# A change to a kernel

A Trainium2 kernel in Tile for eight cores. Each change is traced through the code before it is run; then its result is given, and at the end why.

## The inputs

From the reference program:

~~~python
D_MODEL = 1024
BATCH = 1
SEQ = 256
DEPTH = 1
CHUNK = 64
Q_BLOCK = 2 * CHUNK
HEAD_DIM = 64
CONV_CH = 256
CONV_W = 3
SB_HEADS = 6
FOX_HEADS = 6
SB_DIM = SB_HEADS * HEAD_DIM
FOX_DIM = FOX_HEADS * HEAD_DIM
D_MIX = CONV_CH + SB_DIM + FOX_DIM
D_IN = 3 * CONV_CH + 3 * SB_DIM + 3 * FOX_DIM + FOX_HEADS
N_MOD = 6
N_EXPERTS = 32
TOP_K = 4
D_EXPERT = D_MODEL
SWIGLU_ALPHA = 1.702
SWIGLU_LIMIT = 7.0
EPS = 1e-6
kernel_name = 'hybrid_conv_stickbreak_fox_moe_adaln'
_drawn_inputs = setup_float32
def setup_float32(seed: int = 0) -> dict:
    key = jax.random.key(0)
    ks = jax.random.split(key, 24)
    nrm = jax.random.normal
    f32 = jnp.float32
    L, D, E = DEPTH, D_MODEL, N_EXPERTS
    return {
        'x': nrm(ks[0], (BATCH, SEQ, D), f32),
        'c': nrm(ks[1], (BATCH, D), f32),
        'norm1_g': 1.0 + 0.05 * nrm(ks[2], (L, D), f32),
        'w_ada': 0.5 * D ** -0.5 * nrm(ks[3], (L, D, N_MOD * D), f32),
        'b_ada': 0.02 * nrm(ks[4], (L, N_MOD * D), f32),
        'w_in': D ** -0.5 * nrm(ks[5], (L, D, D_IN), f32),
        'conv_w': CONV_W ** -0.5 * nrm(ks[6], (L, CONV_W, CONV_CH), f32),
        'sb_q_g': 1.0 + 0.05 * nrm(ks[7], (L, HEAD_DIM), f32),
        'sb_k_g': 1.0 + 0.05 * nrm(ks[8], (L, HEAD_DIM), f32),
        'fox_q_g': 1.0 + 0.05 * nrm(ks[9], (L, HEAD_DIM), f32),
        'fox_k_g': 1.0 + 0.05 * nrm(ks[10], (L, HEAD_DIM), f32),
        'fox_f_b': 2.0 + 0.5 * nrm(ks[11], (L, FOX_HEADS), f32),
        'out_norm_g': 1.0 + 0.05 * nrm(ks[12], (L, D_MIX), f32),
        'w_out': D_MIX ** -0.5 * nrm(ks[13], (L, D_MIX, D), f32),
        'norm2_g': 1.0 + 0.05 * nrm(ks[14], (L, D), f32),
        'router_w': D ** -0.5 * nrm(ks[15], (L, D, E), f32),
        'router_b': 0.01 * nrm(ks[16], (L, E), f32),
        'w_mlp1': D ** -0.5 * nrm(ks[17], (L, E, D, 2 * D_EXPERT), f32),
        'b_mlp1': 0.01 * nrm(ks[18], (L, E, 2 * D_EXPERT), f32),
        'w_mlp2': D_EXPERT ** -0.5 * nrm(ks[19], (L, E, D_EXPERT, D), f32),
        'b_mlp2': 0.01 * nrm(ks[20], (L, E, D), f32),
    }
def setup_float32(seed=0):
    import zlib
    import numpy as np
    out = dict(_drawn_inputs(seed))
    spreads = {}
    factors = {'sb_q_g': 5.896,
     'sb_k_g': 6.644,
     'fox_q_g': 6.262,
     'fox_k_g': 5.046,
     'router_b': 3.484,
     'b_mlp1': 28.214,
     'b_mlp2': 34.867}
    for name, (base, spread) in spreads.items():
        noise = np.random.default_rng([zlib.crc32(name.encode()), seed]).standard_normal(out[name].shape)
        drawn = base * np.exp(spread * noise) if base else spread * noise
        out[name] = __import__('jax').numpy.asarray(drawn.astype(out[name].dtype))
    for name, factor in factors.items():
        out[name] = (out[name] * factor).astype(out[name].dtype)
    return out
def setup_inputs():
    return {k: jnp.asarray(v).astype(jnp.bfloat16) for k, v in setup_float32(0).items()}
~~~

## The kernel

This version passes the check below.

~~~python
from concourse import mybir
import concourse.bass as bass
from concourse import dve_ops
BF = mybir.dt.bfloat16
F32 = mybir.dt.float32
AF = mybir.ActivationFunctionType
OP = mybir.AluOpType
AX = mybir.AxisListType
def input_shard_spec():
    a = ("core_a", "core_b", "hbm")
    return {
        "w_mlp1": (None, a, None, None),
        "w_mlp2": (None, a, None, None),
        "b_mlp1": (None, a, None),
        "b_mlp2": (None, a, None),
        "w_out": (None, None, a),
        "w_ada": (None, None, a),
        "b_ada": (None, a),
        "router_w": (None, a, None),
    }
def kernel(tc, ins, outs):
    with tc.sbuf_pool(name="sb", bufs=1) as sb, tc.psum_pool(name="ps", bufs=1) as pp:
        with tc.manual_schedule(engines={mybir.EngineType.Pool}):
            _body(tc, ins, outs, sb, pp)
def _body(tc, ins, outs, sb, pp):
    nc = tc.nc
    PE, ACT, DVE, POOL, SP = nc.tensor, nc.scalar, nc.vector, nc.gpsimd, nc.sync
    pid = nc.partition_id()
    seq = [0]
    def T(shape, dt=BF, name=None, tag=None, bufs=None):
        seq[0] += 1
        kw = {}
        if tag is not None:
            kw["tag"] = tag
        if bufs is not None:
            kw["bufs"] = bufs
        return sb.tile(shape, dt, name=name or f"t{seq[0]}", **kw)
    def P(bank, dt=F32, name=None):
        seq[0] += 1
        return pp.tile([128, 512 if dt == F32 else 1024], dt, name=name or f"p{seq[0]}", tag=f"b{bank}")
    mm = lambda out, lhsT, rhs, start=False, stop=False: PE.matmul(out, lhsT, rhs, start=start, stop=stop, skip_group_check=True)
    w1, w2 = ins["w_mlp1"][0], ins["w_mlp2"][0]
    ACT.preload_act_table_set("natural_log_exp_and_others")
    ones = T([128, 256], name="ones")
    DVE.memset(ones[:], 1.0)
    ident = T([128, 128], name="ident")
    POOL.affine_select(ident[:], ones[:, 0:128], pattern=[[1, 128]], compare_op=OP.is_equal, fill=0.0, base=0, channel_multiplier=-1)
    flow = []
    def stream(out, in_, depth=4):
        d = SP.dma_start(out=out, in_=in_)
        if len(flow) >= depth:
            tc.add_manual_dep(d.ins, flow[-depth].ins.name, mybir.DependencyInfo(mybir.DependencyClass.Sync, mybir.DependencyReason.DATA), reason="bounded prefetch")
        flow.append(d)
    crow = T([8, 128], name="crow")
    SP.dma_start(out=crow[:], in_=ins["c"][0].rearrange("(k p) -> k p", p=128))
    vr = T([64, 128], name="vr")
    DVE.memset(vr[:], 0.0)
    wav = ins["w_ada"][0].rearrange("(k p) f -> p k f", p=128)
    bar = T([6, 128], name="bar")
    ACT.dma_start(out=bar[:], in_=ins["b_ada"][0].rearrange("(j p) -> j p", p=128))
    x = T([128, 2, 1024], name="x", tag="w2", bufs=8)
    xv = ins["x"][0].rearrange("(b p) d -> p b d", p=128)
    for b in range(2):
        stream(x[:, b, :], xv[:, b, :], 3)
    wada = []
    for h in range(2):
        t = T([128, 4, 768], name=f"wada{h}", tag="w1", bufs=8)
        for g in range(2):
            stream(t[:, 2 * g:2 * g + 2, :], wav[:, 4 * h + 2 * g:4 * h + 2 * g + 2, :], 3)
        wada.append(t)
    wint = T([128, 8, 390], name="win", tag="w1", bufs=8)
    is6 = SP.snap(pid // 6) if hasattr(SP, "snap") else pid // 6
    is7 = SP.snap(pid // 7) if hasattr(SP, "snap") else pid // 7
    wiv = ins["w_in"][0].rearrange("(k p) f -> p k f", p=128)
    offs = []
    for p in range(3):
        off = 768 + 384 * pid + 128 * p - is6 * (3072 - 128 * p) - 256 * is7
        offs.append(nc.s_assert_within(off, 0, 2944, skip_runtime_bounds_check_because="in range for every rank"))
    for h in range(2):
        for p in range(3):
            wd = 134 if p == 2 else 128
            stream(wint[:, 4 * h:4 * h + 4, 128 * p:128 * p + wd], wiv[:, 4 * h:4 * h + 4, bass.ds(offs[p], wd)])
    wo = T([128, 8, 128], name="wo", tag="w2", bufs=8)
    wov = ins["w_out"][0]
    stream(out=wo[0:64, 0:6, :], in_=wov[256:640, :].rearrange("(r p) d -> p r d", p=64))
    stream(out=wo[64:128, 0:6, :], in_=wov[640:1024, :].rearrange("(r p) d -> p r d", p=64))
    stream(out=wo[:, 6:8, :], in_=wov[0:256, :].rearrange("(r p) d -> p r d", p=128))
    identf = T([128, 128], F32, name="identf")
    DVE.tensor_copy(identf[:], ident[:])
    msk = T([128, 384], name="msk")
    DVE.memset(msk[:, 128:256], 1.0)
    for o in (0, 256):
        POOL.affine_select(msk[:, o:o + 128], ones[:, 0:128], pattern=[[1, 128]], compare_op=OP.is_gt, fill=0.0, base=0, channel_multiplier=-1)
    tri = msk[:, 0:128]
    mneg = T([128, 384], name="mneg")
    DVE.tensor_scalar(mneg[:], msk[:], -1e30, None, OP.mult)
    DVE.memset(mneg[:, 128:256], 0.0)
    ntri = T([128, 128], name="ntri")
    negones = T([128, 128], name="negones")
    DVE.memset(negones[:], -1.0)
    POOL.affine_select(ntri[:], negones[:], pattern=[[-1, 128]], compare_op=OP.is_gt, fill=0.0, base=0, channel_multiplier=1)
    trie = T([128, 128], name="trie")
    POOL.affine_select(trie[:], ones[:, 0:128], pattern=[[1, 128]], compare_op=OP.is_ge, fill=0.0, base=0, channel_multiplier=-1)
    blk = T([128, 128], name="blk")
    DVE.memset(blk[:], 0.0)
    DVE.memset(blk[0:64, 0:64], 1.0 / 64)
    DVE.memset(blk[64:128, 64:128], 1.0 / 64)
    iota1 = T([128, 256], name="iota1")
    POOL.iota(iota1[:], pattern=[[1, 256]], base=1, channel_multiplier=0, allow_small_or_imprecise_dtypes=True)
    eps = T([128, 1], F32, name="eps")
    DVE.memset(eps[:], 1e-6)
    onesf = T([128, 128], F32, name="onesf")
    DVE.memset(onesf[:], 1.0)
    POOL.dma_start(out=vr[0:8, :], in_=ins["norm1_g"][0].rearrange("(k p) -> k p", p=128))
    POOL.dma_start(out=vr[8:16, :], in_=ins["norm2_g"][0].rearrange("(k p) -> k p", p=128))
    og = ins["out_norm_g"][0]
    POOL.dma_start(out=vr[16:22, 0:64], in_=og[256:640].rearrange("(r i) -> r i", i=64))
    POOL.dma_start(out=vr[16:22, 64:128], in_=og[640:1024].rearrange("(r i) -> r i", i=64))
    POOL.dma_start(out=vr[22:24, :], in_=og[0:256].rearrange("(r i) -> r i", i=128))
    POOL.dma_start(out=vr[24:30, :], in_=ins["conv_w"][0].rearrange("w (h i) -> (w h) i", i=128))
    for j, n in enumerate(["sb_q_g", "sb_k_g", "fox_q_g", "fox_k_g"]):
        POOL.dma_start(out=vr[30 + j:31 + j, 0:64], in_=ins[n][:, :])
    payf = T([128, 48], F32, name="payf")
    DVE.memset(payf[:, 0:16], 0.0)
    sbuf = [T([128, 2, 256], name=f"st{i}") for i in range(4)]
    for t in sbuf:
        DVE.memset(t[:], 0.0)
    vz = T([128, 4, 128], name="vz")
    DVE.memset(vz[:], 0.0)
    m67 = T([128, 8], F32, name="m67")
    DVE.memset(m67[:], 0.0)
    DVE.memset(m67[:, 6:8], 1.0)
    modall = T([128, 8, 6], F32, name="modall")
    recf = T([128, 8, 48], F32, name="recf")
    rec = T([64, 8, 256], name="rec")
    yall = T([128, 8, 256], name="yall")
    all3 = T([128, 8, 66], F32, name="all3")
    xall = T([128, 8, 256], name="xall")
    rec4 = [T([128, 8, 128], name=f"rec4{b}") for b in range(2)]
    rec5 = [T([128, 8, 128], name=f"rec5{b}") for b in range(2)]
    w1t, w2t = {}, {}
    for e in range(4):
        for q in range(4):
            t = T([128, 8, 512], name=f"w1_{e}_{q}", tag="w1", bufs=8)
            src = w1[e, :, 512 * q:512 * q + 512].rearrange("(k p) f -> p k f", p=128)
            for g in range(4):
                stream(t[:, 2 * g:2 * g + 2, :], src[:, 2 * g:2 * g + 2, :])
            w1t[e, q] = t
        for q in range(4):
            t = T([128, 2, 1024], name=f"w2_{e}_{q}", tag="w2", bufs=8)
            src = w2[e, 256 * q:256 * q + 256, :].rearrange("(k p) f -> p k f", p=128)
            for g in range(2):
                stream(t[:, g, :], src[:, g, :])
            w2t[e, q] = t
    with tc.collective(replica_groups=[list(range(8))], sems=10,
                       shared_outs=[t[:] for t in (modall, recf, rec, yall, all3, xall, *rec4, *rec5)]) as cc:
        def allgather(i, dst, src):
            cc.remote_dma_broadcast_einops(dst[:], src[:], remote_sem=cc.sems[i], repeat="R p f -> S p R f")
            cc.wait_inc(cc.sems[i], 16, acquire=[dst[:]])
        def alltoall(i, dst, src):
            cc.remote_dma_broadcast_einops(dst[:], src[:], remote_sem=cc.sems[i], rearrange="R d S t -> S d R t")
            cc.wait_inc(cc.sems[i], 16, acquire=[dst[:]])
        ctp = P(0, BF)
        PE.transpose(ctp[:, 0:8], crow[:], ident[0:8, 0:8])
        cf = T([128, 8], F32)
        ce = T([128, 8], F32)
        sc = T([128, 8])
        ACT.activation(ce[:], ctp[:, 0:8], AF.Exp, scale=-1.0)
        DVE.tensor_copy(cf[:], ctp[:, 0:8])
        DVE.tensor_scalar(ce[:], ce[:], 1.0, None, OP.add)
        DVE.reciprocal(ce[:], ce[:])
        DVE.tensor_tensor(sc[:], cf[:], ce[:], OP.mult)
        mps = P(1)
        mm(mps[:, 0:6], bar[:], ident[0:6, 0:6], start=True)
        for k in range(8):
            for j in range(6):
                mm(mps[:, j:j + 1], wada[k // 4][:, k % 4, 128 * j:128 * j + 128], sc[:, k:k + 1], stop=(k == 7 and j == 5))
        mine = T([128, 6], F32)
        DVE.tensor_copy(mine[:], mps[:, 0:6])
        allgather(0, modall, mine)
        pay = T([64, 8, 256], name="pay", tag="o0")
        POOL.memset(pay[:, 6:8, :], 0.0)
        fbr = T([1, 8], name="fbr")
        POOL.dma_start(out=fbr[:, 0:6], in_=ins["fox_f_b"][:, :])
        b1r = T([32, 256], name="b1r")
        POOL.dma_start(out=b1r[:], in_=ins["b_mlp1"][0].rearrange("e (h f) -> (e h) f", f=256))
        b2r = T([4, 1024], name="b2r")
        POOL.dma_start(out=b2r[:], in_=ins["b_mlp2"][0])
        rwr = T([128, 32], name="rwr")
        POOL.dma_start(out=rwr[:], in_=ins["router_w"][0])
        rbr = T([1, 32], name="rbr")
        POOL.dma_start(out=rbr[:], in_=ins["router_b"][:, :])
        vtp = P(0, BF)
        PE.transpose(vtp[:, 0:64], vr[:], ident[0:64, 0:64])
        vt = T([128, 64], F32, name="vt")
        DVE.tensor_copy(vt[:], vtp[:, 0:64])
        btp = P(0, BF)
        PE.transpose(btp[:, 0:32], b1r[:, 0:256:2], ident[0:32, 0:32])
        PE.transpose(btp[:, 32:64], b1r[:, 1:256:2], ident[0:32, 0:32])
        bG = T([128, 32], F32, name="bG")
        bL1 = T([128, 32], F32, name="bL1")
        DVE.tensor_scalar(bG[:], btp[:, 0:32], 1.702, None, OP.mult)
        DVE.tensor_scalar(bL1[:], btp[:, 32:64], 1.0, None, OP.add)
        gains = T([64, 2], F32, name="gains")
        DVE.scalar_tensor_tensor(gains[:, 0:1], vt[0:64, 30:31], 0.125, vt[0:64, 31:32], OP.mult, OP.mult)
        DVE.scalar_tensor_tensor(gains[:, 1:2], vt[0:64, 32:33], 0.125, vt[0:64, 33:34], OP.mult, OP.mult)
        junk = T([128, 1024], name="junk", tag="X", bufs=2)
        ssq = T([128, 2], F32)
        for b in range(2):
            ACT.activation(junk[:], x[:, b, :], AF.Square, accum_out=ssq[:, b:b + 1])
        rin = T([128, 2], F32)
        ACT.activation(rin[:], ssq[:], AF.Ln, scale=1.0 / 1024, bias=eps[:])
        ACT.activation(rin[:], rin[:], AF.Exp, scale=-0.5)
        xn = T([128, 2, 1024], name="xn", tag="aT0")
        for b in range(2):
            DVE.tensor_scalar(xn[:, b, :], x[:, b, :], rin[:, b:b + 1], None, OP.mult)
        xtp = [P(2, BF), P(3, BF)]
        for k in range(8):
            for b in range(2):
                PE.transpose(xtp[k // 4][:, (k % 4) * 256 + b * 128:(k % 4) * 256 + b * 128 + 128], xn[:, b, 128 * k:128 * k + 128], ident[:])
        xs = T([128, 2, 128], name="xs")
        DVE.tensor_copy(xs[:], x[:, :, bass.ds(pid * 128, 128)])
        xsp = P(0, BF)
        for b in range(2):
            PE.transpose(xsp[:, b * 128:b * 128 + 128], xs[:, b, :], ident[:])
        xsT = T([128, 256], name="xsT")
        DVE.tensor_copy(xsT[:], xsp[:, 0:256])
        mods = modall[:].rearrange("p r j -> p (r j)")
        A1 = T([128, 8], F32)
        DVE.scalar_tensor_tensor(A1[:], mods[:, 8:16], 1.0, vt[:, 0:8], OP.add, OP.mult)
        hT = T([128, 8, 256], name="hT", tag="aT1")
        for k in range(8):
            src = xtp[k // 4][:, (k % 4) * 256:(k % 4) * 256 + 256]
            if k % 2 == 0:
                ACT.activation(hT[:, k, :], src, AF.Identity, scale=A1[:, k:k + 1], bias=mods[:, k:k + 1])
            else:
                DVE.tensor_scalar(hT[:, k, :], src, A1[:, k:k + 1], mods[:, k:k + 1], OP.mult, OP.add)
        own = T([128, 6], F32, name="own")
        DVE.tensor_copy(own[:], mods.rearrange("p (j s) -> p j s", j=6)[:, :, bass.ds(pid, 1)].rearrange("p j s -> p (j s)"))
        n2 = T([128, 1], F32)
        DVE.tensor_copy(n2[:], vt[:, 8:16][:, bass.ds(pid, 1)])
        A2 = T([128, 1], F32)
        DVE.scalar_tensor_tensor(A2[:], own[:, 4:5], 1.0, n2[:], OP.add, OP.mult)
        wog = T([128, 8, 128], name="wog", tag="wog")
        for r in range(8):
            POOL.tensor_scalar(wog[:, r, :], wo[:, r, :], vt[:, 16 + r:17 + r], None, OP.mult)
        rw = T([128, 32], F32)
        DVE.tensor_copy(rw[:], rwr[:])
        rwa = T([128, 32], F32)
        DVE.tensor_scalar(rwa[:], rw[:], A2[:], None, OP.mult)
        rb8 = T([1, 32], F32)
        DVE.tensor_scalar(rb8[:], rbr[:], 0.125, None, OP.mult)
        sh2b = T([128, 128], F32)
        DVE.tensor_scalar(sh2b[:], onesf[:], own[:, 3:4], None, OP.mult)
        dg2 = T([128, 128], F32)
        DVE.tensor_scalar(dg2[:], identf[:], own[:, 5:6], None, OP.mult)
        pj = [P(4), P(5), P(6)]
        flp = P(7)
        for b in range(2):
            mm(flp[:, 8 * b:8 * b + 6], ones[0:1, 0:128], fbr[:, 0:6], start=(b == 0))
        for k in range(8):
            for b in range(2):
                mm(flp[:, 8 * b:8 * b + 6], hT[:, k, 128 * b:128 * b + 128], wint[:, k, 384:390], stop=False)
            for p in range(3):
                mm(pj[p][:, 0:256], wint[:, k, 128 * p:128 * p + 128], hT[:, k, :], start=(k == 0), stop=(k == 7))
        mm(flp[:, 16:48], sh2b[:], rw[:])
        mm(flp[:, 16:48], onesf[0:1, :], rb8[:], stop=True)
        DVE.tensor_copy(payf[:, 16:48], flp[:, 16:48])
        DVE.tensor_copy(payf[:, 0:16].rearrange("p (b h) -> p b h", b=2)[:, :, 0:6], flp[:, 0:16].rearrange("p (b h) -> p b h", b=2)[:, :, 0:6])
        for p in range(3):
            ACT.activation(pay[:, 2 * p, :], pj[p][0:64, 0:256], AF.Copy)
            DVE.tensor_copy(pay[:, 2 * p + 1, :], pj[p][64:128, 0:256])
        allgather(6, recf, payf)
        alltoall(1, rec, pay)
        aT = [T([128, 8, 256], name=f"aT{i}", tag=f"aT{i}") for i in range(2)]
        for t in aT:
            POOL.memset(t[:], 0.0)
        oh2 = T([128, 4, 1024], name="oh2")
        POOL.memset(oh2[:], 0.0)
        cw = T([128, 3], F32)
        hsel = pid // 7
        DVE.tensor_copy(cw[:], vt[:, 24:30].rearrange("p (w h) -> p w h", h=2)[:, :, bass.ds(hsel, 1)].rearrange("p w h -> p (w h)"))
        m1 = T([128, 1], F32)
        DVE.tensor_copy(m1[:], m67[:, bass.ds(pid, 1)])
        DVE.tensor_scalar(cw[:], cw[:], m1[:], None, OP.mult)
        ccs = T([128, 256], F32, tag="S0")
        ACT.activation(ccs[:], pj[1][:, 0:256], AF.Copy)
        vcv = T([128, 258], F32)
        DVE.memset(vcv[:, 0:2], 0.0)
        DVE.tensor_tensor(vcv[:, 2:258], ccs[:], pj[2][:, 0:256], OP.mult)
        cv = T([128, 256], F32, tag="S1")
        DVE.tensor_scalar(cv[:], vcv[:, 2:258], cw[:, 2:3], None, OP.mult)
        DVE.scalar_tensor_tensor(cv[:], vcv[:, 1:257], cw[:, 1:2], cv[:], OP.mult, OP.add)
        DVE.scalar_tensor_tensor(cv[:], vcv[:, 0:256], cw[:, 0:1], cv[:], OP.mult, OP.add)
        convm = T([128, 256], name="convm")
        DVE.tensor_tensor(convm[:], cv[:], pj[0][:, 0:256], OP.mult)
        csum = T([128, 32], F32, name="csum")
        DVE.tensor_reduce(csum[:], recf[:, :, 16:48].rearrange("p r f -> p f r"), AX.X, OP.add)
        fu = T([128, 2], F32)
        DVE.tensor_scalar(fu[:], recf[:, 5, 0:16].rearrange("p (b h) -> p b h", b=2)[:, :, bass.ds(pid, 1)].rearrange("p b h -> p (b h)"), -1.0, None, OP.mult)
        fa = T([128, 2], F32)
        ACT.activation(fa[:], fu[:], AF.Abs)
        ACT.activation(fa[:], fa[:], AF.Exp, scale=-1.0)
        ACT.activation(fa[:], fa[:], AF.Ln, bias=onesf[:, 0:1])
        DVE.scalar_tensor_tensor(fa[:], fu[:], 0.0, fa[:], OP.max, OP.add)
        fhi = T([128, 2])
        flo = T([128, 2])
        DVE.tensor_copy(fhi[:], fa[:])
        DVE.tensor_tensor(flo[:], fa[:], fhi[:], OP.subtract)
        fhf = T([128, 2], F32)
        flf = T([128, 2], F32)
        DVE.tensor_copy(fhf[:], fhi[:])
        DVE.tensor_copy(flf[:], flo[:])
        fb4 = T([128, 4, 128], name="fb4", tag="S2")
        for b in range(2):
            DVE.tensor_scalar(fb4[:, 2 * b, :], ones[:, 0:128], fhf[:, b:b + 1], None, OP.mult)
            DVE.tensor_scalar(fb4[:, 2 * b + 1, :], ones[:, 0:128], flf[:, b:b + 1], None, OP.mult)
        sq = T([128, 512], name="sq")
        DVE.tensor_tensor(sq[0:64, :], rec[:, 0:2, :].rearrange("p r t -> p (r t)"), rec[:, 0:2, :].rearrange("p r t -> p (r t)"), OP.mult)
        DVE.tensor_tensor(sq[64:128, :], rec[:, 3:5, :].rearrange("p r t -> p (r t)"), rec[:, 3:5, :].rearrange("p r t -> p (r t)"), OP.mult)
        msp = P(0)
        mm(msp[:, :], blk[:], sq[:], start=True, stop=True)
        vtp2 = P(1, BF)
        for i, s in enumerate((2, 5)):
            for b in range(2):
                PE.transpose(vtp2[:, i * 128 + b * 64:i * 128 + b * 64 + 64], rec[:, s, b * 128:b * 128 + 128], ident[0:64, 0:64])
        lnm = T([128, 512], F32)
        ACT.activation(lnm[:], msp[:, :], AF.Ln, bias=eps[:])
        rst = [T([64, 512], F32), T([64, 512], F32)]
        ACT.activation(rst[0][:], lnm[0:64, :], AF.Exp, scale=-0.5)
        ACT.activation(rst[1][:], lnm[64:128, :], AF.Exp, scale=-0.5)
        qk = []
        for i, s in enumerate((0, 3)):
            q = T([64, 256])
            k = T([64, 256])
            DVE.tensor_tensor(k[:], rec[:, s + 1, :], rst[i][:, 256:512], OP.mult)
            DVE.scalar_tensor_tensor(q[:], rec[:, s, :], gains[:, i:i + 1], rst[i][:, 0:256], OP.mult, OP.mult)
            qk.append((q, k))
        for i in range(2):
            DVE.tensor_copy(vz[:, 2 * i:2 * i + 2, 64 * i:64 * i + 64], vtp2[:, i * 128:i * 128 + 128].rearrange("p (b d) -> p b d", b=2))
        q, k = qk[0]
        zp = P(2)
        mm(zp[:, 0:256], k[:, 0:128], q[:], start=True)
        mm(zp[:, 256:384], k[:, 128:256], q[:, 128:256])
        q, k = qk[1]
        fp = P(3)
        mm(fp[:, 0:384], ident[:], mneg[:], start=True)
        mm(fp[:, 0:128], q[:, 0:128], k[:, 0:128])
        mm(fp[:, 128:384], q[:, 128:256], k[:])
        for i in range(2):
            mm(fp[:, 0:128], fb4[:, i, :], trie[:])
            mm(fp[:, 128:256], fb4[:, i, :], trie[:])
            mm(fp[:, 256:384], fb4[:, i, :], ones[:, 0:128])
            mm(fp[:, 256:384], fb4[:, 2 + i, :], trie[:], stop=(i == 1))
        sa = T([128, 384], F32, tag="o1")
        ACT.activation(sa[:], zp[:, 0:384], AF.Abs)
        ACT.activation(sa[:], sa[:], AF.Exp, scale=-1.0)
        ACT.activation(sa[:], sa[:], AF.Ln, bias=onesf[:, 0:1])
        sp = T([128, 384], F32, tag="o2")
        DVE.scalar_tensor_tensor(sp[:], zp[:, 0:384], 0.0, sa[:], OP.max, OP.add)
        spm = T([128, 384])
        DVE.tensor_tensor(spm[:], sp[:], msk[:], OP.mult)
        mm(zp[:, 0:256], ntri[:], spm[:, 0:256])
        mm(zp[:, 128:256], negones[:], spm[:, 256:384])
        mm(zp[:, 256:384], ntri[:], spm[:, 256:384], stop=True)
        nmx = T([128, 2], F32)
        DVE.tensor_reduce(nmx[:, 0:1], fp[:, 0:128], AX.X, OP.max, negate=True)
        DVE.tensor_reduce(nmx[:, 1:2], fp[:, 128:384], AX.X, OP.max, negate=True)
        pr = T([128, 384])
        sm = T([128, 2], F32)
        ACT.activation(pr[:, 0:128], fp[:, 0:128], AF.Exp, bias=nmx[:, 0:1], accum_out=sm[:, 0:1])
        ACT.activation(pr[:, 128:384], fp[:, 128:384], AF.Exp, bias=nmx[:, 1:2], accum_out=sm[:, 1:2])
        DVE.reciprocal(sm[:], sm[:])
        DVE.tensor_scalar(pr[:, 0:128], pr[:, 0:128], sm[:, 0:1], None, OP.mult)
        DVE.tensor_scalar(pr[:, 128:384], pr[:, 128:384], sm[:, 1:2], None, OP.mult)
        lw = T([128, 384], F32, tag="o3")
        DVE.tensor_tensor(lw[:], zp[:, 0:384], sp[:], OP.subtract)
        wt = T([128, 384])
        ACT.activation(wt[:], lw[:], AF.Exp)
        DVE.tensor_tensor(wt[:], wt[:], msk[:], OP.mult)
        prp = P(1, BF)
        PE.transpose(prp[:, 0:128], pr[:, 0:128], ident[:])
        PE.transpose(prp[:, 128:256], pr[:, 128:256], ident[:])
        PE.transpose(prp[:, 256:384], pr[:, 256:384], ident[:])
        prT = T([128, 384])
        DVE.tensor_copy(prT[:], prp[:, 0:384])
        yp = P(0)
        mm(yp[:, 0:256], ident[:], convm[:], start=True)
        mm(yp[:, 0:256], vz[:, 2, :], prT[:, 0:256])
        mm(yp[:, 128:256], vz[:, 3, :], prT[:, 256:384])
        mm(yp[:, 0:256], vz[:, 0, :], wt[:, 0:256])
        mm(yp[:, 128:256], vz[:, 1, :], wt[:, 256:384], stop=True)
        ysq = T([128, 256], tag="S3")
        ACT.activation(ysq[:], yp[:, 0:256], AF.Square)
        ymp = P(3)
        mm(ymp[:, 0:256], blk[:], ysq[:], start=True, stop=True)
        yrs = T([128, 256], F32)
        ACT.activation(yrs[:], ymp[:, 0:256], AF.Ln, bias=eps[:])
        yrb = T([128, 256], F32, tag="S0")
        ACT.activation(yrb[:], yrs[:], AF.Exp, scale=-0.5)
        ypay = T([128, 256], name="ypay")
        DVE.tensor_tensor(ypay[:], yp[:, 0:256], yrb[:], OP.mult)
        allgather(2, yall, ypay)
        op_ = P(4)
        for r in range(8):
            mm(op_[:, 0:256], wog[:, r, :], yall[:, r, :], start=(r == 0), stop=(r == 7))
        x2T = T([128, 256], F32, name="x2T")
        DVE.scalar_tensor_tensor(x2T[:], op_[:, 0:256], own[:, 2:3], xsT[:], OP.mult, OP.add)
        sqT = T([128, 256], tag="S3")
        ACT.activation(sqT[:], x2T[:], AF.Square)
        rlp = P(7)
        for b in range(2):
            mm(rlp[:, b * 33:b * 33 + 32], x2T[:, b * 128:b * 128 + 128], rwa[:], start=(b == 0))
        for b in range(2):
            mm(rlp[:, b * 33 + 32:b * 33 + 33], sqT[:, b * 128:b * 128 + 128], ones[:, 0:1], stop=(b == 1))
        pay3 = T([128, 66], F32, name="pay3")
        DVE.tensor_copy(pay3[:], rlp[:, 0:66])
        allgather(3, all3, pay3)
        x2a = T([128, 256], name="x2a")
        ACT.activation(x2a[:], x2T[:], AF.Copy, scale=A2[:])
        xap = P(6, BF)
        for b in range(2):
            PE.transpose(xap[:, b * 128:b * 128 + 128], x2a[:, b * 128:b * 128 + 128], ident[:])
        payx = T([128, 256], name="payx")
        ACT.activation(payx[:], xap[:, 0:256], AF.Copy)
        allgather(7, xall, payx)
        xp = P(5)
        for b in range(2):
            PE.transpose(xp[:, b * 128:b * 128 + 128], x2T[:, b * 128:b * 128 + 128], identf[:])
        x2 = T([128, 256], F32, name="x2")
        DVE.tensor_copy(x2[:], xp[:, 0:256])
        g2p = P(4)
        mm(g2p[:, 0:128], onesf[:], dg2[:], start=True, stop=True)
        g2b = T([128, 128], F32, name="g2b")
        DVE.tensor_copy(g2b[:], g2p[:, 0:128])
        rs = T([128, 66], F32, name="rs")
        DVE.tensor_reduce(rs[:], all3[:].rearrange("p r f -> p f r"), AX.X, OP.add)
        rinv = T([128, 2], F32, name="rinv")
        ACT.activation(rinv[:], rs[:, 32:66:33], AF.Ln, scale=1.0 / 1024, bias=eps[:])
        ACT.activation(rinv[:], rinv[:], AF.Exp, scale=-0.5)
        lg = T([128, 2, 32], F32, name="lg")
        t8 = T([128, 2, 8], F32)
        rep = T([128, 2, 32], F32)
        mk = T([128, 2, 32], F32, name="mk")
        gt = T([128, 2, 32], F32, name="gt")
        nm = T([128, 2], F32)
        for b in range(2):
            DVE.scalar_tensor_tensor(lg[:, b, :], rs[:, b * 33:b * 33 + 32], rinv[:, b:b + 1], csum[:], OP.mult, OP.add)
            DVE.max(t8[:, b, :], lg[:, b, :])
            DVE.tensor_scalar(nm[:, b:b + 1], t8[:, b, 0:1], -1.0, None, OP.mult)
        DVE.memset(t8[:, :, 4:8], 3e38)
        for b in range(2):
            DVE.match_replace(rep[:, b, :], t8[:, b, :], lg[:, b, :], -3e38)
        DVE.tensor_scalar(mk[:], rep[:], -3e38, None, OP.is_equal)
        m4 = T([128, 2, 4], BF)
        DVE.tensor_copy(m4[:], mk[:, :, bass.ds(pid * 4, 4)])
        cps = P(4)
        mm(cps[0:1, 0:4], ones[:, 0:1], m4[:, 0, :], start=True)
        mm(cps[0:1, 0:4], ones[:, 0:1], m4[:, 1, :], stop=True)
        cnt = T([1, 4], F32)
        cnt2 = T([1, 4], F32)
        cnti = T([1, 8], mybir.dt.int32)
        DVE.tensor_scalar(cnt[:], cps[0:1, 0:4], 32.0, None, OP.max)
        DVE.tensor_copy(cnti[:, 0:4], cnt[:])
        DVE.tensor_scalar(cnt2[:], cnt[:], 128.5, 511.0, OP.is_gt, OP.mult)
        DVE.tensor_scalar(cnt2[:], cnt2[:], 1.0, None, OP.add)
        DVE.tensor_copy(cnti[:, 4:8], cnt2[:])
        for b in range(2):
            last = ACT.activation(gt[:, b, :], lg[:, b, :], AF.Exp, bias=nm[:, b:b + 1])
        pre = ACT.preload_act_table_set("silu_and_others")
        tc.add_manual_dep(pre.ins, last.ins.name, mybir.DependencyInfo(mybir.DependencyClass.NoSync, mybir.DependencyReason.DATA), reason="table order")
        DVE.tensor_tensor(gt[:], gt[:], mk[:], OP.mult)
        gs = T([128, 2], F32)
        DVE.tensor_reduce(gs[:], gt[:], AX.X, OP.add)
        DVE.reciprocal(gs[:], gs[:])
        g4 = T([128, 2, 4], F32)
        for b in range(2):
            DVE.tensor_scalar(g4[:, b, :], gt[:, b, bass.ds(pid * 4, 4)], gs[:, b:b + 1], None, OP.mult)
        g4b = T([128, 2, 4])
        DVE.tensor_copy(g4b[:], g4[:])
        posp = P(5)
        mm(posp[:, 0:4], tri, m4[:, 0, :], start=True)
        mm(posp[:, 4:8], tri, m4[:, 1, :])
        mm(posp[:, 4:8], ones[:, 0:128], m4[:, 0, :], stop=True)
        pm = T([128, 8], F32, name="pm")
        DVE.scalar_tensor_tensor(pm[:], posp[:, 0:8], 1.0, m4[:].rearrange("p b e -> p (b e)"), OP.add, OP.mult)
        gTp = P(6, BF)
        for b in range(2):
            PE.transpose(gTp[0:4, b * 128:b * 128 + 128], g4b[:, b, :], ident[:])
        gT = T([4, 256], name="gT")
        DVE.tensor_copy(gT[:], gTp[0:4, 0:256])
        S = [T([128, 2, 256], name=f"S{e}", tag=f"S{e}") for e in range(4)]
        o = [T([128, 1024], name=f"o{e}", tag=f"o{e}") for e in range(4)]
        with tc.manual_schedule(engines={mybir.EngineType.PE, mybir.EngineType.Activation, mybir.EngineType.DVE, mybir.EngineType.Pool}):
            _moe(locals())
def _tail_half(L, b, yb):
    nc, T, P, mm, cc, ident, g2b, x2, rec4, rec5, outs = (L[k] for k in ("nc", "T", "P", "mm", "cc", "ident", "g2b", "x2", "rec4", "rec5", "outs"))
    pay4 = T([128, 8, 128], name=f"pay4{b}", tag=f"pf{b}")
    nc.scalar.activation(pay4[:, 0:4, :].rearrange("p s i -> p (s i)"), yb[2 * b][:, :], AF.Copy)
    nc.vector.tensor_copy(pay4[:, 4:8, :].rearrange("p s i -> p (s i)"), yb[2 * b + 1][:, :])
    cc.remote_dma_broadcast_einops(rec4[b][:], pay4[:], remote_sem=cc.sems[4 + b], rearrange="R d S t -> S d R t")
def _finish_half(L, b):
    nc, T, P, mm, cc, ident, g2b, x2, rec4, rec5, outs = (L[k] for k in ("nc", "T", "P", "mm", "cc", "ident", "g2b", "x2", "rec4", "rec5", "outs"))
    cc.wait_inc(cc.sems[4 + b], 16, acquire=[rec4[b][:]])
    fin = P(4 + b)
    for r in range(8):
        mm(fin[:, 0:128], ident[:], rec4[b][:, r, :], start=(r == 0), stop=(r == 7))
    fo = T([128, 128], F32)
    pay5 = T([128, 128], name=f"pay5{b}")
    nc.vector.tensor_tensor(fo[:], fin[:, 0:128], g2b[:], OP.mult)
    nc.vector.tensor_tensor(pay5[:], fo[:], x2[:, b * 128:b * 128 + 128], OP.add)
    cc.remote_dma_broadcast_einops(rec5[b][:], pay5[:], remote_sem=cc.sems[8 + b], repeat="R p f -> S p R f")
def _store_half(L, b):
    nc, cc, rec5, outs = (L[k] for k in ("nc", "cc", "rec5", "outs"))
    cc.wait_inc(cc.sems[8 + b], 16, acquire=[rec5[b][:]])
    eng = nc.sync if b == 0 else nc.scalar
    eng.dma_start(out=outs[0][0][128 * b:128 * b + 128, :], in_=rec5[b][:].rearrange("p r i -> p (r i)"))
def _moe(L):
    nc, P, T, mm, ident, mods = (L[k] for k in ("nc", "P", "T", "mm", "ident", "mods"))
    PE, ACT, DVE, POOL = nc.tensor, nc.scalar, nc.vector, nc.gpsimd
    pm, g4, rinv, iota1, xall, aT, S, o, oh2, sbuf = (L[k] for k in ("pm", "g4", "rinv", "iota1", "xall", "aT", "S", "o", "oh2", "sbuf"))
    bG, bL1, w1t, w2t, cnti, gT, b2r = (L[k] for k in ("bG", "bL1", "w1t", "w2t", "cnti", "gT", "b2r"))
    regs, rzero = {}, {}
    ENG = {PE: mybir.EngineType.PE, DVE: mybir.EngineType.DVE, ACT: mybir.EngineType.Activation}
    why = "counts are clamped when they are made"
    def load_n(e):
        for eng in (DVE, PE, ACT):
            n = nc.values_load(cnti[0:1, e:e + 1], engines=(ENG[eng],), min_val=32, max_val=256, skip_runtime_bounds_check_because=why)
            rn = eng.shape_register(2 * e)
            eng.move_shape([rn], [[(1, n)]])
            regs[eng, e, 0] = rn
            if eng is DVE:
                rzero[e] = eng.shape_register(8 + e)
                eng.move_shape([rzero[e]], [[(0, n)]])
    def load_w(e):
        for eng in (DVE, PE, ACT):
            w = nc.values_load(cnti[0:1, 4 + e:5 + e], engines=(ENG[eng],), min_val=1, max_val=512, skip_runtime_bounds_check_because=why)
            rw = eng.shape_register(2 * e + 1)
            eng.move_shape([rw], [[(1, w)]])
            regs[eng, e, 1] = rw
    def dyn(ap, eng, e, i=0):
        return ap.shape_from_register(regs[eng, e, i])
    Xs = {}
    def sel(e):
        t = T([128, 2, 256], name=f"sel{e}", tag="sel", bufs=2)
        g = T([128, 2, 256], name=f"selg{e}", tag="selg", bufs=2)
        for b in range(2):
            p = pm[:, b * 4 + e:b * 4 + e + 1]
            DVE.tensor_scalar(dyn(t[:, b, :], DVE, e), dyn(iota1[:], DVE, e), p, rinv[:, b:b + 1], OP.is_equal, OP.mult)
        for b in range(2):
            p = pm[:, b * 4 + e:b * 4 + e + 1]
            POOL.tensor_scalar(g[:, b, :], iota1[:], p, g4[:, b, e:e + 1], OP.is_equal, OP.mult)
        return t, g
    def gather(e, t, k, bank):
        if e not in Xs:
            Xs[e] = T([128, 8, 256], name=f"X{e}", tag="X", bufs=2)
        X = Xs[e]
        xps = P(bank)
        for b in range(2):
            mm(dyn(xps[:, 0:256], PE, e), xall[:, k, b * 128:b * 128 + 128], dyn(t[:, b, :], PE, e), start=(b == 0), stop=(b == 1))
        if e == 0 and k % 2:
            DVE.tensor_scalar(dyn(X[:, k, :], DVE, e), dyn(xps[:, 0:256], DVE, e), mods[:, 24 + k:25 + k], None, OP.add)
        else:
            ACT.activation(dyn(X[:, k, :], ACT, e), dyn(xps[:, 0:256], ACT, e), AF.Identity, bias=mods[:, 24 + k:25 + k])
    def strans(e, g):
        stp = P(4, BF)
        for c in range(2):
            for b in range(2):
                PE.transpose(stp[:, c * 256 + b * 128:c * 256 + b * 128 + 128], g[:, b, c * 128:c * 128 + 128], ident[:])
        DVE.tensor_copy(S[e][:].rearrange("p c t -> p (c t)"), stp[:, 0:512])
    def layer1(e, hook):
        a, X = aT[e % 2], Xs[e]
        for h in range(8):
            w = w1t[e, h // 2]
            hp = P(h % 4)
            for k in range(8):
                for z in range(2):
                    c0 = (h % 2) * 256 + z
                    mm(dyn(hp[:, z * 256:z * 256 + 256], PE, e), w[:, k, c0:c0 + 255:2], dyn(X[:, k, :], PE, e), start=(k == 0 and z == 0), stop=(k == 7 and z == 1))
            i = e * 8 + h
            s, t1 = sbuf[h % 4][:, 0, :], sbuf[h % 4][:, 1, :]
            ACT.activation(dyn(s, ACT, e), dyn(hp[:, 0:256], ACT, e), AF.Silu, scale=1.702, bias=bG[:, i:i + 1])
            DVE.custom_op(dve_ops.TENSOR_ADD_SAT, out=dyn(t1, DVE, e), in0=dyn(hp[:, 256:512], DVE, e), in1=bL1[:, i:i + 1].to_broadcast([128, 256]).shape_from_register(rzero[e]), s0=8.0, s1=-6.0)
            DVE.tensor_scalar(dyn(s, DVE, e), dyn(s, DVE, e), 7 * 1.702 / (1 + 2.718281828459045 ** (-7 * 1.702)), 1.0 / 1.702, OP.min, OP.mult)
            DVE.custom_op(dve_ops.TENSOR_MUL_SAT, out=dyn(a[:, h, :], DVE, e), in0=dyn(t1, DVE, e), in1=dyn(s, DVE, e), s0=3.3e38, s1=-3.3e38)
            hook(h)
    def layer2(e):
        a = aT[e % 2]
        ob = [P(4), P(5), P(6), P(7)]
        for k in range(8):
            if k == 3 and e < 2:
                load_n(e + 2)
                load_w(e + 2)
            w = w2t[e, k // 2]
            for d in range(2):
                mm(ob[d][:, :], a[:, k, 0:128], w[:, k % 2, d * 512:d * 512 + 512], start=(k == 0), stop=(k == 7))
            for d in range(2):
                mm(dyn(ob[2 + d][:, :], PE, e, 1), a[:, k, 128:256], dyn(w[:, k % 2, d * 512:d * 512 + 512], PE, e, 1), start=(k == 0), stop=(k == 7))
        ACT.activation(dyn(oh2[:, e, 0:512], ACT, e, 1), dyn(ob[2][:, :], ACT, e, 1), AF.Copy)
        DVE.tensor_copy(dyn(oh2[:, e, 512:1024], DVE, e, 1), dyn(ob[3][:, :], DVE, e, 1))
        ACT.activation(o[e][:, 0:512], ob[0][:, :], AF.Copy)
        DVE.tensor_copy(o[e][:, 512:1024], ob[1][:, :])
    def combine(e, yb, bs=(0, 1)):
        for b in bs:
            for d in range(2):
                mm(yb[2 * b + d][:, :], S[e][:, 0, b * 128:b * 128 + 128], o[e][:, d * 512:d * 512 + 512])
                mm(dyn(yb[2 * b + d][:, :], PE, e, 1), S[e][:, 1, b * 128:b * 128 + 128], dyn(oh2[:, e, d * 512:d * 512 + 512], PE, e, 1), stop=(e == 3))
    load_n(0)
    sels = {0: sel(0)}
    for k in range(8):
        gather(0, sels[0][0], k, 4 + k % 4)
    for e in range(4):
        def hook(h):
            if e == 0 and h == 0:
                load_n(1)
            if e == 0 and h in (2, 3):
                load_w(h - 2)
            if e < 3 and h == 1:
                sels[e + 1] = sel(e + 1)
            if h == 4:
                strans(e, sels[e][1])
            if e < 3 and h >= 3:
                for k in range(*((0, 2), (2, 4), (4, 6), (6, 7), (7, 8))[h - 3]):
                    gather(e + 1, sels[e + 1][0], k, (5, 6, 7)[k % 3])
        layer1(e, hook)
        if e == 3:
            yb = [P(0), P(1), P(2), P(3)]
            for b in range(2):
                for d in range(2):
                    mm(yb[2 * b + d][:, :], gT[:, b * 128:b * 128 + 128], b2r[:, d * 512:d * 512 + 512], start=True)
            for i in range(3):
                combine(i, yb)
        layer2(e)
    for b in range(2):
        combine(3, yb, (b,))
        _tail_half(L, b, yb)
    for b in range(2):
        _finish_half(L, b)
    for b in range(2):
        _store_half(L, b)
~~~

## The check

Each version is built for the chip and then run in the instruction-level simulator with its race detector on. The run must end, and the outputs must be finite and agree with the reference within bounds. A version can fail by a data race, a semaphore race, a deadlock, NaN or inf, wrong values, a read of memory that it has not written, or a refusal by the build. The simulator fills memory that was never written with NaN and refuses most reads of bytes that still belong to an earlier tile. Tile gives a tile its slot at its first write; tiles of one tag take their slots in the order in which the code first writes them, while other ready work may be reordered; a deadlock over slots is found when the kernel is built. The race detector takes semaphore waits and drains, with what follows from them, as order. Queue order serves between TensorE's matmuls and transposes, except in the row-tile case below; on another engine it does not order a compute instruction's write after an earlier compute instruction's read, whatever the distance. It also counts as data races, when nothing orders them, two engines on one PSUM bank and 32-partition quadrant, reads included; two matmuls from different row tiles of one tiling mode into one bank and quadrant; and two Pool instructions in which different Q7 cores both read or both write the same 16 partitions, the cores being counted from each operand's start partition. A wait on an engine's compute instruction covers its earlier compute instructions. Most reads of SBUF or PSUM bytes last written under another tensor's name are refused, padding included.

## Change 1, to the kernel above

~~~diff
--- before.py
+++ after.py
@@ -52,7 +52,7 @@
             tc.add_manual_dep(d.ins, flow[-depth].ins.name, mybir.DependencyInfo(mybir.DependencyClass.Sync, mybir.DependencyReason.DATA), reason="bounded prefetch")
         flow.append(d)
     crow = T([8, 128], name="crow")
-    SP.dma_start(out=crow[:], in_=ins["c"][0].rearrange("(k p) -> k p", p=128))
+    ACT.dma_start(out=crow[:], in_=ins["c"][0].rearrange("(k p) -> k p", p=128))
     vr = T([64, 128], name="vr")
     DVE.memset(vr[:], 0.0)
     wav = ins["w_ada"][0].rearrange("(k p) f -> p k f", p=128)
@@ -82,9 +82,9 @@
             stream(wint[:, 4 * h:4 * h + 4, 128 * p:128 * p + wd], wiv[:, 4 * h:4 * h + 4, bass.ds(offs[p], wd)])
     wo = T([128, 8, 128], name="wo", tag="w2", bufs=8)
     wov = ins["w_out"][0]
-    stream(out=wo[0:64, 0:6, :], in_=wov[256:640, :].rearrange("(r p) d -> p r d", p=64))
-    stream(out=wo[64:128, 0:6, :], in_=wov[640:1024, :].rearrange("(r p) d -> p r d", p=64))
-    stream(out=wo[:, 6:8, :], in_=wov[0:256, :].rearrange("(r p) d -> p r d", p=128))
+    stream(wo[0:64, 0:6, :], depth=6, in_=wov[256:640, :].rearrange("(r p) d -> p r d", p=64))
+    stream(wo[64:128, 0:6, :], depth=6, in_=wov[640:1024, :].rearrange("(r p) d -> p r d", p=64))
+    stream(wo[:, 6:8, :], depth=6, in_=wov[0:256, :].rearrange("(r p) d -> p r d", p=128))
     identf = T([128, 128], F32, name="identf")
     DVE.tensor_copy(identf[:], ident[:])
     msk = T([128, 384], name="msk")
@@ -502,7 +502,7 @@
 def _finish_half(L, b):
     nc, T, P, mm, cc, ident, g2b, x2, rec4, rec5, outs = (L[k] for k in ("nc", "T", "P", "mm", "cc", "ident", "g2b", "x2", "rec4", "rec5", "outs"))
     cc.wait_inc(cc.sems[4 + b], 16, acquire=[rec4[b][:]])
-    fin = P(4 + b)
+    fin = P(b)
     for r in range(8):
         mm(fin[:, 0:128], ident[:], rec4[b][:, r, :], start=(r == 0), stop=(r == 7))
     fo = T([128, 128], F32)
@@ -586,7 +586,7 @@
             hook(h)
     def layer2(e):
         a = aT[e % 2]
-        ob = [P(4), P(5), P(6), P(7)]
+        ob = [P(4), P(5), P(6), P(7)] if e < 3 else [P(0), P(1), P(2), P(3)]
         for k in range(8):
             if k == 3 and e < 2:
                 load_n(e + 2)
@@ -605,12 +605,21 @@
             for d in range(2):
                 mm(yb[2 * b + d][:, :], S[e][:, 0, b * 128:b * 128 + 128], o[e][:, d * 512:d * 512 + 512])
                 mm(dyn(yb[2 * b + d][:, :], PE, e, 1), S[e][:, 1, b * 128:b * 128 + 128], dyn(oh2[:, e, d * 512:d * 512 + 512], PE, e, 1), stop=(e == 3))
+    yb = []
     load_n(0)
     sels = {0: sel(0)}
     for k in range(8):
         gather(0, sels[0][0], k, 4 + k % 4)
     for e in range(4):
         def hook(h):
+            if e == 3 and h == 1:
+                yb.extend([P(4), P(5), P(6), P(7)])
+                for b in range(2):
+                    for d in range(2):
+                        mm(yb[2 * b + d][:, :], gT[:, b * 128:b * 128 + 128], b2r[:, d * 512:d * 512 + 512], start=True)
+            if e == 3 and h >= 2:
+                b = h % 2
+                combine((h - 2) // 2, yb, (b,))
             if e == 0 and h == 0:
                 load_n(1)
             if e == 0 and h in (2, 3):
@@ -623,13 +632,6 @@
                 for k in range(*((0, 2), (2, 4), (4, 6), (6, 7), (7, 8))[h - 3]):
                     gather(e + 1, sels[e + 1][0], k, (5, 6, 7)[k % 3])
         layer1(e, hook)
-        if e == 3:
-            yb = [P(0), P(1), P(2), P(3)]
-            for b in range(2):
-                for d in range(2):
-                    mm(yb[2 * b + d][:, :], gT[:, b * 128:b * 128 + 128], b2r[:, d * 512:d * 512 + 512], start=True)
-            for i in range(3):
-                combine(i, yb)
         layer2(e)
     for b in range(2):
         combine(3, yb, (b,))
~~~

### Trace

1. Hunks in order.
- `crow` load moves from `SP.dma_start` to `ACT.dma_start`; buffer `crow` [8,128].
- Three `wo` loads pass `depth=6`; tag `w2`, same slices and sources.
- `_finish_half`: `fin = P(4 + b)` becomes `P(b)`; tags b4, b5 to b0, b1.
- `layer2`: `ob` for e == 3 becomes P(0)..P(3), tags b0..b3.
- `_moe`: `yb = []` before the expert loop. The hook at e == 3, h == 1 creates P(4)..P(7) and seeds them from `gT` and `b2r`. At h = 2..7 it calls `combine((h - 2) // 2, yb, (b,))` with b = h % 2.
- The old block after `layer1(3)`, with `yb = [P(0), P(1), P(2), P(3)]` and three full combines, is removed.

2. `crow` on ACT. The Trainium skill's DMA page lists plain copies from ACT as HWDGE, the same class as SP. The writer stays one DMA into `crow`, and its reader `PE.transpose(ctp[:, 0:8], crow[:], ident[0:8, 0:8])` follows with a wait that Tile generates. The source is a plain row view with no cast. This closes.

3. `stream(wo[0:64, 0:6, :], depth=6, in_=...)`. Does it bind? The signature is `def stream(out, in_, depth=4)`; one positional, two keywords, so yes. Entries before it in `flow`: x gives 2, wada 4, win 6, so indices 0 to 11. The three loads are 12, 13, 14 and wait on `flow[-6]`, that is 6, 7, 8, all earlier loads. The next stream, for `w1_0_0`, is index 15 and waits on 11. Every edge points backward, so no cycle arises. Only prefetch distance changes; data edges to `wog` come from tile tracking.

4. The hook's name handling. `yb.extend(...)` mutates the enclosing list and never assigns `yb` inside `hook`, so no local shadows it. After the loop `combine(3, yb, (b,))` and `_tail_half(L, b, yb)` see four tiles. With e == 3 the order inside one hook call is seed or combine first, then `strans` at h == 4.

5. Combine coverage by hand. h = 2: e 0, b 0. h = 3: e 0, b 1. h = 4: e 1, b 0. h = 5: e 1, b 1. h = 6: e 2, b 0. h = 7: e 2, b 1. Each of experts 0..2 reaches both token halves once. Operands `S[i]`, `o[i]`, `oh2[:, i]` for i = 0..2 were written in earlier trips, `o[2]` by `layer2(2)`. Columns of `oh2` beyond the dynamic width hold zeros from `POOL.memset(oh2[:], 0.0)`. Arithmetic is complete.

6. Accumulation bits. Each seed matmul has `start=True` and fills a whole bank over 128 partitions; the later combine matmuls carry no start. Per the Trainium skill's PSUM page, a start clears bits only in its own bank, and the layer-1 tiles interleaved here live in banks 0..3. So sums would accumulate in banks 4..7 as long as nobody else writes those banks in between. Step 8 examines that.

7. Entry to banks 4..7 at e == 3, h == 1. Previous holders are `ob` of `layer2(2)`: ob[0] is b4, through ob[3] on b7. Their last reads are the four evacuations at the end of `layer2(2)`, written before `layer1(3)` in ACT and DVE order. Those depend only on layer-2 matmuls, already earlier on PE. So the seeds obtain their slots. No gather runs at e == 3 because of `if e < 3 and h >= 3`, so banks 5, 6, 7 see no further layer-1 claimant.

8. Bank 4 during `layer1(3)`. Question: does anything else claim tag b4 while `yb[0]` lives? The line `if h == 4:` with `strans(e, sels[e][1])` has no guard on e, so it runs at e == 3. Inside, `stp = P(4, BF)` is a tile of tag `b4`, and the pool is `bufs=1`, so there is one slot. `strans` is untouched by the diff.

At h == 1 the seed `mm(yb[0][:, :], ...)` takes b4. At h == 4, after `combine(1, yb, (0,))`, the first `PE.transpose(stp[...])` needs the slot and must wait until `yb[0]` is released.

The release follows all accessors of `yb[0]`. Still to come are `combine(2, yb, (0,))` at h == 6, `combine(3, yb, (0,))` after `layer2(3)`, and the ACT copy `yb[2 * b][:, :]` in `_tail_half` with b = 0.

9. Can that release happen without the transpose? `combine(3, ...)` reads `S[3][:, 0, ...]` as stationary operand. `S[3]` is written solely by `DVE.tensor_copy(S[e][:]..., stp[:, 0:512])`, which reads the transposes in `stp`. So the chain is: transpose into `stp` waits for release of `yb[0]`; release waits for `combine(3)`; `combine(3)` waits for `S[3]`; `S[3]` waits for the transpose.

This is a cycle through data alone. PE is also inside `tc.manual_schedule`, so the h == 6 combine and all of `layer2(3)` sit behind the transpose in its queue. No reordering frees it.

Could the older code have met the same thing? There `yb` held b0..b3 and was created after `layer1(3)`, so `stp` had b4 free between `ob` of expert 2 and `ob` of expert 3. The move of `yb` to b4 is what creates the overlap.

10. Remaining places. `layer2(3)` on b0..b3: prior holders are hp tiles of h = 4..7, read by ACT Silu and by `TENSOR_ADD_SAT` before the activations in `aT[1]` that layer 2 consumes are finished. They release without any need of layer 2. `fin = P(b)`: b0 and b1 held ob[0] and ob[1], evacuated at the end of `layer2(3)`, ahead of `combine(3)`. Neither forms a cycle. The removed block carried no explicit waits. The semaphores `cc.sems[4 + b]` and `cc.sems[8 + b]` are untouched.

11. Weighing. The bank 4 cycle is certain on every schedule and is met while slots are assigned, when the kernel is built. Nothing else found competes. Overwriting of `yb[0]` by the transposes, which would give wrong values, cannot occur first, because the slot is never granted. The forecast is a deadlock over tag `b4` between `yb[0]` and `stp` of `strans(3)`.

Verdict before the run: it deadlocks (chance of passing: 3 in 100).

### Result

The version deadlocked.

~~~text
concourse.bass_interp.DeadlockException: Deadlock detected!
Tile p289_1873 (needed by I-1874, InstMatmult from kernel.py::569) is waiting for a slot of tag 'b4' of pool 'ps' (bufs=1); all of that tag's slots are held by p282_1790.
If the tiles on a line above must be live at the same time, raise bufs= for their tag or give some of them another tag.
Core 0, ins I-1875, InstMatmult from kernel.py::569 deadlocked waiting for instruction I-1874, InstMatmult from kernel.py::569 to start in instruction I-1875
Core 0, ins I-1876, InstMatmult from kernel.py::569 deadlocked waiting for instruction I-1875, InstMatmult from kernel.py::569 to start in instruction I-1876
Core 0, ins I-1878, InstTensorCopy from kernel.py::570 deadlocked waiting for instruction I-1874, InstMatmult from kernel.py::569 to complete in instruction I-1878
Core 0, ins I-1878, InstTensorCopy from kernel.py::570 deadlocked waiting for instruction I-1876, InstMatmult from kernel.py::569 to complete in instruction I-1878
Core 0, ins I-1878, InstTensorCopy from kernel.py::570 deadlocked waiting for instruction I-1877, InstMatmult 
~~~

## Trying a fix

Steps 8 and 9 found it: p282 is `yb[0]`, p289 is `stp` of `strans(3)`, and I-1874 is its first transpose at line 569. The copy at 570, I-1878, waits behind it; the message is cut there. A repair must finish `strans(3)` before the seeds take `b4`.

~~~diff
--- before.py
+++ after.py
@@ -627,5 +627,5 @@
             if e < 3 and h == 1:
                 sels[e + 1] = sel(e + 1)
-            if h == 4:
+            if h == (4 if e < 3 else 0):
                 strans(e, sels[e][1])
             if e < 3 and h >= 3:
~~~

At e == 3, h == 0 tag `b4` waits only for the evacuation of `ob[0]` of expert 2, already queued. `sels[3]` dates from e == 2, h == 1, so its Pool writes need nothing later. `stp` is then released by its DVE copy before the seeds at h == 1, and `S[3]` keeps its own tag until `combine(3)`. The new wait on PE points backward. What remains is a hidden fault in the early combines or in `fin = P(b)`; none was found by reading. Chance of passing: 90 in 100.

The patched version passed the check.

The run confirms that the patched version builds and passes; it was not run on a chip. The patch cures the fault for the check and keeps all of the change. The `strans(3)` transposes now stand in TensorE's queue at h == 0 and wait there for the evacuation of expert 2's `ob[0]`. The sentence that a repair "must finish `strans(3)` before the seeds take `b4`" is too strict: giving `stp` of `strans(3)` a tag that no long-lived tile holds, such as one of the layer-1 tags b0 to b3, would also break this cycle.

## Why change 1 failed

The rule is in the message: a new tile waits while a live tile holds its tag's only slot, here because the PSUM pool is opened with `bufs=1`. If the holder's last use needs that new tile's result, the wait closes on itself. Before the change `yb` used b0 to b3 and was created after `layer1(3)`, so b4 was free for `stp` at h == 4.

On a chip. The build stops while the instructions are being ordered, so no program exists and nothing reaches a chip.

The trace in hindsight. Steps 8 and 9 decided it and hold: the first noticed that `if h == 4:` has no guard on e, the second followed the chain through `S[3]`.

The recounted numbers agree: stream indices 0 to 11 before `wo`, waits of 12, 13, 14 on 6, 7, 8, index 15 on 11, and six hook combines covering experts 0 to 2 on both halves.

The patched version keeps the `crow` move, the `wo` depth, `ob` on b0 to b3 and `fin = P(b)`, and passes with them together, which agrees with steps 2, 3 and 10. No run tested one of those hunks alone.

To carry over. When a long-lived PSUM accumulator moves to an earlier point and another bank, list every tile of that bank's tag first written during its new lifetime, helper calls included, and check whether any remaining use of the accumulator needs one of them, through data or because that use stands behind the tile's first write in a queue whose order is fixed.
